# A change to a kernel

A Trainium2 kernel in Tile for eight cores. Each change is traced through the code before it is run; then its result is given, and at the end why.

## The inputs

From the reference program:

~~~python
D_MODEL = 1024
BATCH = 1
SEQ = 256
DEPTH = 2
BLOCK_Q = 128
DIFF_HEADS = 4
DIFF_QK_DIM = 32
DIFF_V_DIM = 64
FOX_HEADS = 6
FOX_HEAD_DIM = 64
MLA_HEADS = 6
MLA_Q_RANK = 256
MLA_KV_RANK = 128
MLA_NOPE_DIM = 64
MLA_ROPE_DIM = 32
MLA_V_DIM = 64
ROPE_THETA = 10000.0
REL_BUCKETS = 32
REL_MAX_DIST = 128
DIFF_WIDTH = DIFF_HEADS * DIFF_V_DIM
FOX_WIDTH = FOX_HEADS * FOX_HEAD_DIM
MLA_WIDTH = MLA_HEADS * MLA_V_DIM
MIX_WIDTH = DIFF_WIDTH + FOX_WIDTH + MLA_WIDTH
IN_SIZES = (
    DIFF_HEADS * 2 * DIFF_QK_DIM,
    DIFF_HEADS * 2 * DIFF_QK_DIM,
    DIFF_WIDTH,
    FOX_WIDTH,
    FOX_WIDTH,
    FOX_WIDTH,
    FOX_HEADS,
    MLA_Q_RANK,
    MLA_KV_RANK,
    MLA_ROPE_DIM,
)
IN_WIDTH = sum(IN_SIZES)
IN_OFFSETS = tuple(int(o) for o in np.cumsum(IN_SIZES)[:-1])
D_FF_DENSE = 2816
N_EXPERTS = 8
TOP_K = 2
D_FF_EXPERT = 3584
N_DENSE = (DEPTH + 1) // 2
N_MOE = DEPTH // 2
NORM_EPS = 1e-6
kernel_name = "hymba_style_diff_fox_mla_moe_trunk"
~~~

The reference program's inputs, by name, type and shape, before any split over the cores:

~~~text
x: bfloat16 [1, 256, 1024]
c: bfloat16 [1, 1024]
w_ada: bfloat16 [2, 1024, 6144]
b_ada: bfloat16 [2, 6144]
attn_norm: bfloat16 [2, 1024]
ffn_norm: bfloat16 [2, 1024]
w_in: bfloat16 [2, 1024, 2342]
b_forget: bfloat16 [2, 6]
diff_lambda: bfloat16 [2, 4, 32]
diff_subln: bfloat16 [2, 64]
rel_bias: bfloat16 [32, 4]
mla_q_norm: bfloat16 [2, 256]
mla_kv_norm: bfloat16 [2, 128]
w_uq: bfloat16 [2, 256, 576]
w_ukv: bfloat16 [2, 128, 768]
w_out: bfloat16 [2, 1024, 1024]
ffn_w_gate: bfloat16 [1, 1024, 2816]
ffn_w_up: bfloat16 [1, 1024, 2816]
ffn_w_down: bfloat16 [1, 2816, 1024]
router_w: bfloat16 [1, 1024, 8]
moe_w_gate: bfloat16 [1, 8, 1024, 3584]
moe_w_up: bfloat16 [1, 8, 1024, 3584]
moe_w_down: bfloat16 [1, 8, 3584, 1024]
final_norm: bfloat16 [1024]
~~~

## The kernel

This version passes the check below. Parts that the changes do not touch are left out, as marked.

~~~python
import math
import numpy as np
import ml_dtypes
import concourse.bass as bass
from concourse import mybir
BF = mybir.dt.bfloat16
F32 = mybir.dt.float32
F16 = mybir.dt.float16
FR = mybir.dt.float32r
I32 = mybir.dt.int32
ALU = mybir.AluOpType
ACT = mybir.ActivationFunctionType
AX = mybir.AxisListType
ALL = ("core_a", "core_b", "hbm")
NEG = -1e30
NSLOT = 10
GROUPS = [list(range(8))]
def input_shard_spec():
    return {
        "w_ada": (None, None, ALL),
        "b_ada": (None, ALL),
        "ffn_w_gate": (None, None, ALL),
        "ffn_w_up": (None, None, ALL),
        "ffn_w_down": (None, ALL, None),
        "moe_w_gate": (None, ALL, None, None),
        "moe_w_up": (None, ALL, None, None),
        "moe_w_down": (None, ALL, None, None),
    }
def _bf(a):
    return np.ascontiguousarray(np.asarray(a, dtype=np.float32).astype(ml_dtypes.bfloat16))
def _t5_bucket(n):
    max_exact = 16
    n = np.maximum(n, 0)
    nf = np.maximum(n, 1).astype(np.float32)
    large = max_exact + (np.log(nf / np.float32(max_exact)) / np.float32(math.log(128 / max_exact)) * np.float32(16)).astype(np.int32)
    large = np.minimum(large, 31)
    return np.where(n < max_exact, n, large)
def _constants():
# ... lines 39 to 41 left out
    bf, fp16 = ml_dtypes.bfloat16, np.float16
    tri = (j[:, None] <= j[None, :]).astype(np.float32).reshape(2, 128, 256).transpose(1, 0, 2).reshape(128, 512)
    pr = np.zeros((128, 2, 128), np.float32)
    for col in range(128):
        d = col % 32
        pr[96 + d, 0, col] = 1
        pr[96 + (d + 16) % 32, 1, col] = 1
    c["id16"] = np.ascontiguousarray(np.concatenate([np.eye(128).astype(bf).view(np.uint16), np.eye(128).astype(fp16).view(np.uint16)], axis=1)).view(bf)
    c["c16"] = np.ascontiguousarray(np.concatenate([
        (p[:, None] < p[None, :]).astype(np.float32).astype(bf).view(np.uint16),
        tri.astype(bf).view(np.uint16), pr.reshape(128, 256).astype(bf).view(np.uint16)], axis=1)).view(bf)
    oh = np.zeros((8, 128, 288), np.float32)
    u = np.arange(288)
    w = np.arange(285)
# ... lines 56 to 67 left out
    cs, sn = np.cos(ang), np.sin(ang) * sign
    sc = np.zeros((128, 4), np.float32)
    sc[:, 0] = np.where(p < 64, 0.0, -(96 ** -0.5))
    sc[:, 1] = np.where(p < 64, -0.125, 0.0)
    bones = (p[:, None] // 64 == p[None, :] // 64).astype(np.float32)
    rep = np.zeros((128, 128), np.float32)
    rep[:32] = p[None, :] % 32 == np.arange(32)[:, None]
    m4 = np.broadcast_to((p[:, None] // 32 == np.arange(4)[None, :])[:, None, :], (128, 2, 4)).reshape(128, 8)
    c["c32"] = np.ascontiguousarray(np.concatenate([
        cs, sn, np.broadcast_to(j.astype(np.float32), (128, 256)), bones, rep, sc, m4], axis=1).astype(np.float32))
    c["pc32"] = np.ascontiguousarray(np.concatenate([
        np.concatenate([cs[:, 32 * r:32 * r + 32], sn[:, 32 * r:32 * r + 32],
                        np.broadcast_to((np.arange(8) == r).astype(np.float32), (128, 8))], axis=1) for r in range(8)], axis=0).astype(np.float32))
    return c
def kernel(tc, ins, outs):
    nc = tc.nc
    V, S, G, T, Y = nc.vector, nc.scalar, nc.gpsimd, nc.tensor, nc.sync
    con = {k: nc.inline_tensor(v, name="c_" + k) for k, v in _constants().items()}
# ... lines 86 to 88 left out
    cp = es.enter_context(tc.sbuf_pool(name="const", bufs=1))
    mp = es.enter_context(tc.sbuf_pool(name="wts", bufs=1))
    ap_ = es.enter_context(tc.sbuf_pool(name="act", bufs=1))
    ps = es.enter_context(tc.psum_pool(name="ps", bufs=1))
    S.preload_act_table_set("natural_log_exp_and_others")
    pid = Y.partition_id()
    def bc(ap, axis, n):
        a = ap.unsqueeze(axis)
        shp = list(a.shape)
        shp[axis] = n
        return a.to_broadcast(shp)
    def psum(shape, tag, bufs, dt=F32):
        return ps.tile(shape, dt, tag=tag, bufs=bufs, name="p_" + tag)
    def act(shape, dt, tag, bufs=1, name=None):
        return ap_.tile(shape, dt, tag=tag, bufs=bufs, name=name or tag)
    def order(i, prev):
        tc.add_manual_dep(i.ins, prev.ins.name, mybir.DependencyInfo(mybir.DependencyClass.NoSync, mybir.DependencyReason.DATA), reason="order")
        return i
    gates = []
    def load(dst, src, slow=False, eng=Y):
        d = eng.dma_start(out=dst, in_=src, allow_slow_non_contiguous=True) if slow else eng.dma_start(out=dst, in_=src)
        for g in gates[-1:]:
            tc.add_manual_dep(d.ins, g.ins.name, mybir.DependencyInfo(mybir.DependencyClass.Sync, mybir.DependencyReason.DATA), reason="pace")
        return d
    def wtile(shape, name):
        return mp.tile(shape, BF, tag="mw", bufs=NSLOT, name=name)
    rows = cp.tile([60, 128], BF, name="rows")
    rowsb = cp.tile([8, 128], BF, name="rowsb")
    load(rows[0:8, :], ins["c"].rearrange("o (k p) -> (o k) p", p=128), eng=S)
    id16 = cp.tile([128, 256], BF, name="id16")
    load(id16[:], con["id16"][:, :])
    ident, identh = id16[:, 0:128], id16[:, 128:256].bitcast(F16)
    xall = act([128, 2, 1024], BF, "hT", name="xall")
    load(xall[:], ins["x"][0].rearrange("(b p) f -> p b f", p=128))
    load(rows[48:60, :], ins["b_ada"].rearrange("l (j p) -> (l j) p", p=128), eng=S)
    load(rows[8:24, :], ins["attn_norm"].rearrange("l (k p) -> (l k) p", p=128), eng=S)
    load(rows[24:40, :], ins["ffn_norm"].rearrange("l (k p) -> (l k) p", p=128), eng=S)
    load(rows[40:48, :], ins["final_norm"].rearrange("(k p) -> k p", p=128), eng=S)
    relb = cp.tile([128, 4], BF, name="relb")
    for g in range(4):
        load(relb[32 * g:32 * g + 32, :], ins["rel_bias"][:, :], slow=True, eng=S)
    wada = {}
    def load_ada(l):
        wada[l] = []
        for hf in range(2):
            w = wtile([128, 4, 768], f"wada{l}{hf}")
            load(w[:], ins["w_ada"][l, hf * 512:(hf + 1) * 512].rearrange("(k p) f -> p k f", p=128))
            wada[l].append(w)
# ... lines 137 to 141 left out
    def load_win(l):
        src = ins["w_in"][l].rearrange("(k p) c -> p k c", p=128)
        wi = wtile([128, 8, 384], f"wi{l}")
        for i, o in enumerate((offA, offB, offC)):
            load(wi[:, :, i * 128:(i + 1) * 128], src[:, :, bass.ds(o, 128)])
        wff = cp.tile([128, 8, 6], BF, name=f"wff{l}")
        load(wff[:], src[:, :, 1920:1926], slow=True)
        return dict(wi=wi, wff=wff)
    def load_mla(l):
        uq = act([128, 2, 576], BF, "uq")
        load(uq[:], ins["w_uq"][l].rearrange("(k p) c -> p k c", p=128))
        ukv = act([128, 768], BF, "ukv")
        load(ukv[:], ins["w_ukv"][l])
        return dict(uq=uq, ukv=ukv)
    def load_wo(l):
        wo = []
        for hf in (1, 0):
            w = wtile([128, 4, 1024], f"wo{l}{hf}")
            load(w[:], ins["w_out"][l, hf * 512:(hf + 1) * 512].rearrange("(k p) c -> p k c", p=128))
            wo.insert(0, w)
        return dict(wo=wo)
    L = [{}, {}]
# ... lines 164 to 166 left out
    cT = cp.tile([128, 8], F32, name="cT")
    V.tensor_copy(cT[:], prow[:])
    csg = cp.tile([128, 8], F32, name="csg")
# ... lines 170 to 173 left out
    cact = cp.tile([128, 8, 2], F16, name="cact")
# ... lines 175 to 178 left out
    vec = cp.tile([128, 68], F32, name="vec")
    V.tensor_copy(vec[:, 0:60], pvec[:])
    mods, As = {}, {}
    def mod_own(l):
        pm = psum([128, 6, 2], "sm", 1)
        for k in range(8):
            for j in range(6):
                T.matmul(pm[:, j, :], wada[l][k // 4][:, k % 4, j * 128:(j + 1) * 128], cact[:, k, :],
                         start=k + j == 0, stop=k == 7, skip_group_check=True)
        mm = cp.tile([128, 6], F32, name=f"mod_own{l}")
        V.tensor_tensor(mm[:], pm[:, :, 0], vec[:, 48 + 6 * l:54 + 6 * l], ALU.add)
        V.tensor_tensor(mm[:], mm[:], pm[:, :, 1], ALU.add)
        return mm, cp.tile([128, 8, 6], F32, name=f"mod{l}")
    def mod_done(l, every):
        mods[l] = every[:].rearrange("p r j -> p (r j)").rearrange("p (c k) -> p c k", k=8)
        for i, (cs, g0) in enumerate(((1, 8 + 8 * l), (4, 24 + 8 * l))):
            a = cp.tile([128, 8], F32, name=f"A{l}{i}")
            V.scalar_tensor_tensor(a[:], mods[l][:, cs, :], 1.0, vec[:, g0:g0 + 8], ALU.add, ALU.mult)
            As[l, i] = a
# ... lines 198 to 200 left out
        cc.wait_inc(cc.sems[0], inc, acquire=[every0[:]])
    mod_done(0, every0)
    ones = cp.tile([128, 128], F32, name="ones")
    V.memset(ones[:], 1.0)
    onesb = cp.tile([128, 128], BF, name="onesb")
    V.memset(onesb[:], 1.0)
    onesr = cp.tile([128, 128], FR, name="onesr")
    V.tensor_copy(onesr[:], ones[:])
    eps = cp.tile([128, 1], F32, name="eps")
    V.memset(eps[:], 1e-6)
    qq = cp.tile([128, 13 * 256], F16, name="qq")
    G.memset(qq[:], 0.0)
    q4 = qq[:].rearrange("p (s a b t) -> p s a b t", s=13, a=2, b=4)
    pts = []
    sq0 = act([128, 8, 256], FR, "kk", name="sq0")
    for g in range(2):
        pt = psum([128, 4, 256], "big", 3, BF)
        for kk in range(4):
# ... lines 219 to 229 left out
    for g in range(2):
        V.tensor_tensor(xr[:, 4 * g:4 * g + 4, :], pts[g][:], bc(rs0[:], 1, 4), ALU.mult)
    gates.append(cc.last_trigger)
    pc16 = cp.tile([128, 544], BF, name="pc16")
    load(pc16[:], con["pc16"][bass.ds(pid * 128, 128), :])
    oht, maskt = pc16[:, 0:288], pc16[:, 288:544]
    L[0].update(load_mla(0))
    load(rowsb[0:4, :], ins["mla_q_norm"].rearrange("l (k p) -> (l k) p", p=128))
    load(rowsb[4:6, :], ins["mla_kv_norm"][:, :])
    for hh in range(2):
        load(rowsb[6:8, hh * 64:(hh + 1) * 64], ins["diff_subln"][:, :])
    bfg = cp.tile([128, 2, 6], BF, name="bfg")
    load(bfg[:], ins["b_forget"][:, :].unsqueeze(0).to_broadcast([128, 2, 6]), slow=True)
    xin = act([32, 1024], BF, "th", 2, name="xin")
    load(xin[:], ins["x"][0, bass.ds(pid * 32, 32), :])
    c16 = cp.tile([128, 896], BF, name="c16")
    load(c16[:], con["c16"][:, :])
    stri, tri, perm = c16[:, 0:128], c16[:, 128:640], c16[:, 640:896]
    c32 = cp.tile([128, 1036], F32, name="c32")
    load(c32[:], con["c32"][:, :])
    rope, iota, bones, repm, scales, m4 = c32[:, 0:512], c32[:, 512:768], c32[:, 768:896], c32[:, 896:1024], c32[:, 1024:1028], c32[:, 1028:1036]
    pc32 = cp.tile([128, 72], F32, name="pc32")
    load(pc32[:], con["pc32"][bass.ds(pid * 128, 128), :])
    ropeq, ownsel = pc32[:, 0:64].rearrange("p (a t) -> p a t", a=2), pc32[:, 64:72]
    dl = cp.tile([128, 2, 4, 32], BF, name="dl")
    load(dl[:], ins["diff_lambda"][:, :, :].unsqueeze(0).to_broadcast([128, 2, 4, 32]), slow=True)
    split_last = [None]
    def split(hi, lo, src):
        split_last[0] = S.copy(hi, src)
        V.tensor_tensor(lo, src, hi, ALU.subtract)
    hc0 = act([128, 2, 8, 256], F16, "hc", name="hc0")
    for k in range(8):
        h32 = act([128, 256], F32, "h32", 3)
        A, B = As[0, 0][:, k:k + 1], mods[0][:, 0, k:k + 1]
# ... lines 264 to 266 left out
        else:
            S.activation(h32[:], xr[:, k, :], ACT.Identity, scale=A, bias=B)
            S.copy(hc0[:, 0, k, :], h32[:])
        V.tensor_tensor(hc0[:, 1, k, :], h32[:], hc0[:, 0, k, :], ALU.subtract)
    relp = cp.tile([128, 156], BF, name="relp")
    V.memset(relp[:], 0.0)
    for g in range(4):
        V.tensor_copy(relp[32 * g:32 * g + 32, 28 + g:156].rearrange("p (h j) -> p h j", j=32)[:, :, 0] if g == 0 else
                      relp[32 * g:32 * g + 32, 28 + g:28 + g + 97:32], relb[32 * g:32 * g + 32, :])
    dbias = cp.tile([128, 256], F32, name="dbias")
    def rel_table():
        pb = psum([128, 256], "acc", 2)
        for m in range(8):
            T.matmul(pb[:], relp[:, 28 - 4 * m:156 - 4 * m], oht[:, 28 - 4 * m:284 - 4 * m], start=m == 0, stop=False)
        T.matmul(pb[:], ident, maskt, start=False, stop=True)
        V.tensor_scalar(dbias[:], pb[:], 32 ** 0.5, None, ALU.mult)
    def own_x():
        pt = psum([128, 8, 32], "tp", 2, BF)
        for k in range(8):
            T.transpose(pt[:, k, :], xin[:, k * 128:(k + 1) * 128], ident[0:32, 0:32])
        x = act([128, 8, 32], F32, "xT", 2)
        V.tensor_copy(x[:], pt[:])
        return x
    def rstd(x):
        sq = act([128, 8, 32], F32, "sqx")
        V.tensor_tensor(sq[:], x[:], x[:], ALU.mult)
        sr = act([128, 32], F32, "sqr")
        V.tensor_reduce(sr[:], sq[:].rearrange("p k t -> p t k"), AX.X, ALU.add)
        pr = psum([128, 32], "sm", 1)
        T.matmul(pr[:], ones[:], sr[:], start=True, stop=True)
        r = act([128, 32], F32, "rsx")
        S.activation(r[:], pr[:], ACT.Ln, bias=eps[:], scale=1.0 / 1024)
        S.activation(r[:], r[:], ACT.Exp, scale=-0.5)
        return r
    def norm_pair(x, A, B):
        r = rstd(x)
        t1 = act([128, 8, 32], F32, "nm1")
        V.tensor_tensor(t1[:], x[:], bc(A[:], 2, 32), ALU.mult)
        V.tensor_tensor(t1[:], t1[:], bc(r[:], 1, 8), ALU.mult)
        V.tensor_tensor(t1[:], t1[:], bc(B, 2, 32), ALU.add)
        hp = act([128, 2, 8, 32], F16, "nmhp")
        split(hp[:, 0], hp[:, 1], t1[:])
        return hp
    def gather_h(h, n):
        hT = act([128, 8, n, 8, 32], F16, "hT")
        with tc.collective(replica_groups=GROUPS, shared_outs=[hT[:]], sems=1) as cc:
            inc = cc.remote_dma_broadcast_einops(hT[:].rearrange("p r a k t -> p r (a k t)"), h[:, 0:n].rearrange("p a k t -> p (a k t)"),
                                                 remote_sem=cc.sems[0], repeat="R p f -> S p R f")
            cc.wait_inc(cc.sems[0], inc, acquire=[hT[:]])
        return hT
    def token_order(hT, n):
        hc = act([128, n, 8, 256], F16, "hc")
        for a in range(n):
            for i in range(2):
                V.tensor_copy(hc[:, a, 4 * i:4 * i + 4, :].rearrange("p k (r t) -> p r k t", r=8), hT[:, :, a, 4 * i:4 * i + 4, :])
        return hc
    def residual(pr, x, g):
        t1 = act([128, 8, 32], F32, "nm1")
        V.tensor_tensor(t1[:], pr[:], bc(g, 2, 32), ALU.mult)
        xn = act([128, 8, 32], F32, "xT", 2)
        V.tensor_tensor(xn[:], x[:], t1[:], ALU.add)
        return xn
    def late_vec():
        pv = psum([128, 8], "tp", 2, BF)
        T.transpose(pv[:], rowsb[:], ident[0:8, 0:8])
        V.tensor_copy(vec[:, 60:68], pv[:])
    def prep(l):
# ... lines 334 to 338 left out
        for k in range(2):
            g = vec[:, 60 + 2 * l + k:61 + 2 * l + k]
            def hv(a, lo, c, o=0, n=None):
                return uqp[:, k, a, lo:lo + 6 * c].rearrange("p (h c) -> p h c", h=6)[:, :, o:o + (n or c)]
            for lo, c, o, n, s0 in ((0, 64, 0, 64, 0), (384, 32, 0, 32, 64), (576, 32, 0, 16, 80), (576, 32, 16, 16, 64)):
                src = uqv[:, k, :, s0:s0 + n]
                S.activation(hv(0, lo, c, o, n), src, ACT.Copy, scale=g)
                V.scalar_tensor_tensor(hv(1, lo, c, o, n), src, g, hv(0, lo, c, o, n), ALU.mult, ALU.subtract)
        ukvg = act([128, 2, 6, 64], BF, "ukvg")
        G.tensor_copy(ukvg[:].rearrange("p a h c -> p h a c"), ukv[:].rearrange("p (h a c) -> p h a c", h=6, a=2))
        lam_init = 0.8 - 0.6 * math.exp(-0.3 * l)
        lp = cp.tile([128, 2, 32], F32, name=f"lp{l}")
        dlv = dl[:, l].rearrange("p (a b) d -> p a b d", b=2)
        V.tensor_tensor(lp[:], dlv[:, :, 0, :], dlv[:, :, 1, :], ALU.mult)
        le = cp.tile([128, 2], F32, name=f"le{l}")
        V.tensor_reduce(le[:], lp[:], AX.X, ALU.add)
        S.activation(le[:], le[:], ACT.Exp)
        nlam = cp.tile([128, 1], F32, name=f"nlam{l}")
        V.tensor_tensor(nlam[:], le[:, 1:2], le[:, 0:1], ALU.subtract)
        V.tensor_scalar(nlam[:], nlam[:], -lam_init, None, ALU.add)
        subg = cp.tile([128, 1], F32, name=f"subg{l}")
        V.tensor_scalar(subg[:], vec[:, 66 + l:67 + l], 1.0 - lam_init, None, ALU.mult)
        w.update(uqp=uqp, ukvg=ukvg, nlam=nlam, subg=subg)
    def attention(l, x, hc, hT, after_exchange):
        w = L[l]
        wi = w["wi"]
        rhs = (lambda a, k: hc[:, a, k, :]) if hT is None else (lambda a, k: hT[:, :, a, k, :])
        qs = act([128, 8, 2, 32], F16, "qs")
# ... lines 367 to 369 left out
        def mmA(k):
            for a in range(2):
                T.matmul(pA[:], wi[:, k, 0:128], rhs(a, k), start=k + a == 0, stop=k + a == 8)
        def mmB(k):
            for a in range(2):
                T.matmul(pB[:], wi[:, k, 128:256], rhs(a, k), start=k + a == 0, stop=k + a == 8)
        def mmC(k):
            for a in range(2):
                for b in range(2):
                    T.matmul(pC[:, b * 128:(b + 1) * 128], hc[:, a, k, b * 128:(b + 1) * 128], wi[:, k, 256:384],
                             start=k + a + b == 0, stop=k + a == 8, skip_group_check=True)
# ... lines 381 to 396 left out
        kk = act([128, 8, 2, 256], F16, "kk")
        vv = act([128, 8, 2, 256], F16, "vv")
        with tc.collective(replica_groups=GROUPS, shared_outs=[qT[:], kk[:], vv[:]], sems=3) as cc:
# ... lines 400 to 405 left out
            cc.wait_inc(cc.sems[0], i1, acquire=[qT[:]])
            cc.wait_inc(cc.sems[1], i2, acquire=[kk[:]])
            cc.wait_inc(cc.sems[2], i3, acquire=[vv[:]])
        gates.append(cc.last_trigger)
# ... lines 410 to 427 left out
        lhx = act([128, 2, 2, 8, 32], F16, "lhx")
        G.tensor_copy(lhx[:].rearrange("p a b h t -> p (a b h) t"), bc(lh[:].rearrange("p a b h -> p (a b h)"), 2, 32))
        after_exchange()
        for mm in range(2):
# ... lines 432 to 441 left out
        def pr3(s, kf):
            q = [q4[:, s, a].rearrange("p b t -> p (b t)") for a in range(2)]
            return [(q[0], kf(0)), (q[0], kf(1)), (q[1], kf(0))]
        def K(r):
            return lambda a: kk[:, r, a, :]
        def Kn(i):
            return lambda a: kn[:, i, a, :]
        def Kr(a):
            return kr[:, a, :]
        triv = tri.rearrange("p (b k) -> p b k", b=2)
        def dec(h0):
            return [(lhx[:, a, b, h0:h0 + 4, :].rearrange("p h t -> p (h t)"), triv[:, b, :]) for a in range(2) for b in range(2)]
        def scores(g):
            sp = psum([128, 256], "big", 3)
            for i, (a, b) in enumerate(g):
                T.matmul(sp[:], a, b, start=i == 0, stop=i == len(g) - 1)
            return sp
# ... lines 459 to 462 left out
        for i, (o, c0, c1) in enumerate(((0, 0, 128), (0, 128, 256), (0, 256, 384), (384, 0, 128), (384, 128, 256), (576, 0, 128), (576, 128, 256))):
# ... lines 464 to 503 left out
        for n, (r0, c0, sl, b0) in enumerate(((0, 0, 10, 2), (32, 0, 10, 3), (64, 0, 11, 0), (96, 0, 11, 1), (0, 1, 12, 2), (32, 1, 12, 3))):
            rw_ = slice(r0, r0 + 32)
            (V.tensor_copy if n % 3 else G.tensor_copy)(q4[rw_, sl, :, b0, :], qx[rw_, 3 + c0])
        krt = act([128, 2, 256], F32, "krt")
# ... lines 508 to 529 left out
        pp = [None]
        nmm = [0]
        def out_proj(ks):
            if pp[0] is None:
                pp[0] = psum([128, 8, 32], "big", 3)
            for k in ks:
                for f in range(8):
                    for a in range(2):
                        T.matmul(pp[0][:, f, :], w["wo"][k // 4][:, k % 4, f * 128:(f + 1) * 128], mg[:, k, a, :],
                                 start=nmm[0] == 0, stop=nmm[0] >= 112, skip_group_check=True)
                        nmm[0] += 1
# ... lines 541 to 605 left out
        pp = pp[0]
        return residual(pp, x, mods[l][:, 2, :])
    def exchange_sum(halves, x, g, extra=None):
        n = halves[0].shape[2]
        recv = [act([128, 8, n, 128], F16, "hc" if i else "hT", name=f"recv{i}") for i in range(2)]
        souts = [r[:] for r in recv] + ([extra[1][:]] if extra else [])
        with tc.collective(replica_groups=GROUPS, shared_outs=souts, sems=2 + bool(extra)) as cc:
            if extra:
                i0 = cc.remote_dma_broadcast_einops(extra[1][:], extra[0][:], remote_sem=cc.sems[2], repeat="R p f -> S p R f")
            incs = [cc.remote_dma_broadcast_einops(recv[i][:].rearrange("p r a f -> p r (a f)"), halves[i].rearrange("p s a f -> p s (a f)"),
                                                   remote_sem=cc.sems[i], rearrange="R p S f -> S p R f") for i in range(2)]
            if extra:
                cc.wait_inc(cc.sems[2], i0, acquire=[extra[1][:]])
            for i in range(2):
                cc.wait_inc(cc.sems[i], incs[i], acquire=[recv[i][:]])
        pr = psum([128, 8, 32], "acc", 2)
        for i in range(2):
            for j in range(8 * n):
                T.matmul(pr[:, 4 * i:4 * i + 4, :].rearrange("p f t -> p (f t)"), identh, recv[i][:, j // n, j % n, :],
                         start=j == 0, stop=j == 8 * n - 1)
        return residual(pr, x, g)
    mchunks = []
    wg_src = ins["moe_w_gate"][0, 0].rearrange("(k p) f -> p k f", p=128)
    wu_src = ins["moe_w_up"][0, 0].rearrange("(k p) f -> p k f", p=128)
    wd_src = ins["moe_w_down"][0, 0].rearrange("(k p) f -> p k f", p=128)
    def load_moe(n):
        for _ in range(n):
            i = len(mchunks)
            if i == 21:
                return
            c, kind = i // 3, i % 3
            if kind == 2:
                t = wtile([128, 4, 1024], "wd")
                load(t[:], wd_src[:, c * 4:(c + 1) * 4, :])
            else:
                t = wtile([128, 8, 512], "wg" if kind == 0 else "wu")
                load(t[:], (wg_src, wu_src)[kind][:, :, c * 512:(c + 1) * 512])
            mchunks.append(t)
    ffn = {}
    def loads0():
        L[0].update(load_wo(0))
        ffn["gu"] = []
        for g, nm in enumerate(("ffn_w_gate", "ffn_w_up")):
            t = wtile([128, 8, 352], f"ffn{g}")
            load(t[:], ins[nm][0].rearrange("(k p) f -> p k f", p=128))
            ffn["gu"].append(t)
        ffn["d"] = wtile([128, 3, 1024], "ffnd")
        load(ffn["d"][:, 0:2, :], ins["ffn_w_down"][0, 0:256].rearrange("(k p) f -> p k f", p=128))
        load(ffn["d"][0:96, 2, :], ins["ffn_w_down"][0, 256:352])
        load_ada(1)
    late_vec()
    rel_table()
    x0 = own_x()
    prep(0)
    xT = attention(0, x0, hc0, None, loads0)
    h = norm_pair(xT, As[0, 1], mods[0][:, 3, :])
    hT = gather_h(h, 2)
    order(S.preload_act_table_set("exp_and_others"), split_last[0])
    actv = act([128, 3, 2, 256], F16, "wT", name="fact")
    for f in range(3):
        n = 128 if f < 2 else 96
        pgu = [psum([128, 256], "big", 3) for _ in range(2)]
        for gi in range(2):
            for k in range(8):
                for a in range(2):
                    mm = T.matmul(pgu[gi][0:n, :], ffn["gu"][gi][:, k, f * 128:f * 128 + n], hT[:, :, a, k, :], start=k + a == 0, stop=k + a == 8)
                    if f + gi + k + a == 0:
# ... lines 673 to 675 left out
                        rw = cp.tile([128, 8, 8], BF, name="rw")
# ... lines 677 to 679 left out
        th = act([128, 256], F32, "th", 2)
        last_tanh = S.activation(th[0:n], pgu[0][0:n], ACT.Tanh, scale=0.5)
# ... lines 682 to 688 left out
    for f in range(8):
        pd = psum([128, 256], "big", 3)
# ... lines 691 to 695 left out
        split(sd[:, :, 0, f % 4, :], sd[:, :, 1, f % 4, :], pd[:].rearrange("p (s t) -> p s t", s=8))
    xT = exchange_sum([sd[:].rearrange("p s a f t -> p s a (f t)") for sd in sends], xT, mods[0][:, 5, :], (mm1, every1))
    mod_done(1, every1)
    def loads1():
        load_moe(5)
    h = norm_pair(xT, As[1, 0], mods[1][:, 0, :])
    hT = gather_h(h, 2)
    xT = attention(1, xT, None, hT, loads1)
    h = norm_pair(xT, As[1, 1], mods[1][:, 3, :])
    pl = psum([32, 8], "sm", 1)
    for k in range(8):
        for a in range(2):
# ... lines 708 to 720 left out
    cmb = act([32, 8], F32, "cmb")
    V.tensor_scalar(cmb[:], lg[:], m8[:, 1:2], e2[:], ALU.is_ge, ALU.mult)
    V.tensor_tensor(cmb[:], cmb[:], ew[:], ALU.mult)
    call = act([32, 8, 8], F32, "call")
    hT = act([128, 8, 256], F16, "hT", name="hTm")
    with tc.collective(replica_groups=GROUPS, shared_outs=[hT[:], call[:]], sems=2) as cc:
        i1 = cc.remote_dma_broadcast_einops(hT[:], h[:, 0].rearrange("p k t -> p (k t)"), remote_sem=cc.sems[0], repeat="R p f -> S p R f")
        i2 = cc.remote_dma_broadcast_einops(call[:], cmb[:], remote_sem=cc.sems[1], repeat="R p f -> S p R f")
        cc.wait_inc(cc.sems[0], i1, acquire=[hT[:]])
        cc.wait_inc(cc.sems[1], i2, acquire=[call[:]])
    gates.append(cc.last_trigger)
    load_moe(21)
    order(S.preload_act_table_set("exp_and_others"), ewi)
    hc = token_order(hT[:].rearrange("p r (a k t) -> p r a k t", a=1, k=8), 1)
# ... lines 735 to 742 left out
    cw = act([128, 2], F32, "cw")
    V.tensor_reduce(cw[:], cws[:].rearrange("p (b r) -> p b r", b=2), AX.X, ALU.add)
    sel = act([128, 2], F32, "sel")
# ... lines 746 to 748 left out
    pp = psum([128, 3], "sm", 1)
# ... lines 750 to 754 left out
    pos = act([128, 2], F32, "pos")
    V.tensor_copy(pos[:], pp[:, 0:2])
    cnt = act([128, 1], I32, "cnt")
    V.tensor_copy(cnt[:], pp[:, 2:3])
    htm = act([128, 2, 8, 128], F16, "kk", name="htm")
    for b in range(2):
        for kk in range(2):
            tp = psum([128, 4, 128], "tp", 2, F16)
            for k2 in range(4):
                T.transpose(tp[:, k2, :], hc[:, 0, kk * 4 + k2, b * 128:(b + 1) * 128], identh)
            (V.tensor_copy if kk else S.copy)(htm[:, b, kk * 4:kk * 4 + 4, :], tp[:])
    FT, CH = 28, 4
    ysend = [act([128, 8, 1, 4, 32], F16, f"ysend{i}") for i in range(2)]
    tanhs = []
    def moe_pass(c0, accumulate):
        C = 128
        P = act([128, 2, C], F16, "P")
        Pw = act([128, 2, C], F16, "Pw")
        for b in range(2):
            V.tensor_scalar(P[:, b, :], iota[:, c0:c0 + C], pos[:, b:b + 1], sel[:, b:b + 1], ALU.is_equal, ALU.mult)
            V.tensor_scalar(Pw[:, b, :], P[:, b, :], cw[:, b:b + 1], None, ALU.mult)
        xg = act([128, 8, C], F16, "lhx", name="xg")
        for k4 in range(2):
            px = psum([128, 4, C], "big", 3)
            for k in range(4):
                for b in range(2):
                    T.matmul(px[:, k, :], htm[:, b, 4 * k4 + k, :], P[:, b, :], start=b == 0, stop=b == 1)
            (V.tensor_copy if k4 else S.copy)(xg[:, 4 * k4:4 * k4 + 4, :], px[:])
        PT = act([128, 2, 128], F16, "PT")
        tp = psum([128, 2, 128], "tp", 2, F16)
        for b in range(2):
            T.transpose(tp[:, b, :], Pw[:, b, :], identh)
        V.tensor_copy(PT[:], tp[:])
        py = [psum([128, 4, C], "acc", 2) for _ in range(2)]
        for c in range(FT // CH):
            if accumulate:
                wgt, wut, wdt = wtile([128, 8, 512], "wg"), wtile([128, 8, 512], "wu"), wtile([128, 4, 1024], "wd")
                Y.dma_start(out=wgt[:], in_=wg_src[:, :, c * 512:(c + 1) * 512])
                Y.dma_start(out=wut[:], in_=wu_src[:, :, c * 512:(c + 1) * 512])
                Y.dma_start(out=wdt[:], in_=wd_src[:, c * 4:(c + 1) * 4, :])
            else:
                wgt, wut, wdt = mchunks[3 * c:3 * c + 3]
            for f in range(CH):
                pgu = psum([128, 2, C], "big", 3)
                for gi, wt in ((0, wgt), (1, wut)):
                    for k in range(8):
                        T.matmul(pgu[:, gi, :], wt[:, k, f * 128:(f + 1) * 128], xg[:, k, :], start=k == 0, stop=k == 7)
                th = act([128, C], F32, "mth", 3)
                tanhs.append(S.activation(th[:], pgu[:, 0, :], ACT.Tanh, scale=0.5))
                V.scalar_tensor_tensor(th[:], th[:], 1.0, pgu[:, 0, :], ALU.add, ALU.mult)
                ac = act([128, C], F16, "mac", 3)
                V.scalar_tensor_tensor(ac[:], th[:], 0.5, pgu[:, 1, :], ALU.mult, ALU.mult)
                fi = c * CH + f
                for ft in range(8):
                    T.matmul(py[ft // 4][:, ft % 4, :], wdt[:, f, ft * 128:(ft + 1) * 128], ac[:],
                             start=fi == 0 and ft % 4 == 0, stop=fi == FT - 1, skip_group_check=True)
        yT = act([128, 8, C], F16, "krt", name="yT")
        ys = act([128, 8, 128], F16, "qs", name="ys")
        for i in range(2):
            (V.tensor_copy if i else S.copy)(yT[:, 4 * i:4 * i + 4, :], py[i][:])
            tp = psum([128, 4, 128], "tp", 2, F16)
            for j in range(4):
                T.transpose(tp[:, j, :], yT[:, 4 * i + j, :], identh)
            (V.tensor_copy if i else S.copy)(ys[:, 4 * i:4 * i + 4, :], tp[:])
            for ft in range(4):
                pd = psum([128, 8, 32], "big", 3)
                T.matmul(pd[:].rearrange("p s t -> p (s t)"), ys[:, 4 * i + ft, :], PT[:].rearrange("p b t -> p (b t)"), start=True, stop=True)
                dst = ysend[i][:, :, 0, ft, :]
                if accumulate:
                    V.tensor_tensor(dst, pd[:], dst, ALU.add)
                else:
                    (V.tensor_copy if ft % 2 else S.copy)(dst, pd[:])
    moe_pass(0, False)
    order(S.preload_act_table_set("natural_log_exp_and_others"), tanhs[-1])
    n_own = nc.values_load(cnt[0:1, 0:1], min_val=0, max_val=256)
    with tc.If(n_own > 128):
        moe_pass(128, True)
    xT = exchange_sum([y[:].rearrange("p s a f t -> p s a (f t)") for y in ysend], xT, mods[1][:, 5, :])
    r = rstd(xT)
    t1 = act([128, 8, 32], F32, "nm1")
    V.tensor_tensor(t1[:], xT[:], bc(vec[:, 40:48], 2, 32), ALU.mult)
# ... lines 836 to 839 left out
        tp = psum([32, 4, 128], "tp", 2, BF)
# ... lines 841 to 843 left out
    ya = mp.tile([32, 8, 512], BF, tag="mw", bufs=NSLOT, name="ya0")
    yb = mp.tile([32, 8, 512], BF, tag="mw", bufs=NSLOT, name="ya1")
# ... lines 846 to 850 left out
    ov = out[0].rearrange("(r t) f -> t r f", r=8)
    for i, t in enumerate(ys_):
        (Y if i else S).dma_start(out=ov[:, :, i * 512:(i + 1) * 512], in_=t[:])
    es.close()
~~~

## The check

Each version is built for the chip and then run in the instruction-level simulator with its race detector on. The run must end, and the outputs must be finite and agree with the reference within bounds. A version can fail by a data race, a semaphore race, a deadlock, NaN or inf, wrong values, a read of memory that it has not written, or a refusal by the build. The simulator fills memory that was never written with NaN and refuses most reads of bytes that still belong to an earlier tile. Tile gives a tile its slot at its first write; tiles of one tag take their slots in the order in which the code first writes them, while other ready work may be reordered; a deadlock over slots is found when the kernel is built. The race detector takes semaphore waits and drains, with what follows from them, as order. Queue order serves between TensorE's matmuls and transposes, except in the row-tile case below; on another engine it does not order a compute instruction's write after an earlier compute instruction's read, whatever the distance. It also counts as data races, when nothing orders them, two engines on one PSUM bank and 32-partition quadrant, reads included; two matmuls from different row tiles of one tiling mode into one bank and quadrant; and two Pool instructions in which different Q7 cores both read or both write the same 16 partitions, the cores being counted from each operand's start partition. A wait on an engine's compute instruction covers its earlier compute instructions. Most reads of SBUF or PSUM bytes last written under another tensor's name are refused, padding included.

## Change 1, to the kernel above

~~~diff
--- before.py
+++ after.py
@@ -14,6 +14,7 @@
 ALL = ("core_a", "core_b", "hbm")
 NEG = -1e30
 NSLOT = 10
+NMO = 8
 GROUPS = [list(range(8))]
 def input_shard_spec():
     return {
@@ -47,8 +48,8 @@
         pr[96 + d, 0, col] = 1
         pr[96 + (d + 16) % 32, 1, col] = 1
     c["id16"] = np.ascontiguousarray(np.concatenate([np.eye(128).astype(bf).view(np.uint16), np.eye(128).astype(fp16).view(np.uint16)], axis=1)).view(bf)
+    c["stri"] = _bf((p[:, None] < p[None, :]).astype(np.float32))
     c["c16"] = np.ascontiguousarray(np.concatenate([
-        (p[:, None] < p[None, :]).astype(np.float32).astype(bf).view(np.uint16),
         tri.astype(bf).view(np.uint16), pr.reshape(128, 256).astype(bf).view(np.uint16)], axis=1)).view(bf)
     oh = np.zeros((8, 128, 288), np.float32)
     u = np.arange(288)
@@ -74,7 +75,8 @@
     rep[:32] = p[None, :] % 32 == np.arange(32)[:, None]
     m4 = np.broadcast_to((p[:, None] // 32 == np.arange(4)[None, :])[:, None, :], (128, 2, 4)).reshape(128, 8)
     c["c32"] = np.ascontiguousarray(np.concatenate([
-        cs, sn, np.broadcast_to(j.astype(np.float32), (128, 256)), bones, rep, sc, m4], axis=1).astype(np.float32))
+        cs, sn, bones, sc], axis=1).astype(np.float32))
+    c["m32"] = np.ascontiguousarray(np.concatenate([np.broadcast_to(j.astype(np.float32), (128, 256)), rep, m4], axis=1).astype(np.float32))
     c["pc32"] = np.ascontiguousarray(np.concatenate([
         np.concatenate([cs[:, 32 * r:32 * r + 32], sn[:, 32 * r:32 * r + 32],
                         np.broadcast_to((np.arange(8) == r).astype(np.float32), (128, 8))], axis=1) for r in range(8)], axis=0).astype(np.float32))
@@ -90,6 +92,8 @@
     mp = es.enter_context(tc.sbuf_pool(name="wts", bufs=1))
     ap_ = es.enter_context(tc.sbuf_pool(name="act", bufs=1))
     ps = es.enter_context(tc.psum_pool(name="ps", bufs=1))
+    scratch = ExitStack()
+    sp_ = [scratch.enter_context(tc.sbuf_pool(name="at", bufs=1))]
     S.preload_act_table_set("natural_log_exp_and_others")
     pid = Y.partition_id()
     def bc(ap, axis, n):
@@ -100,7 +104,9 @@
     def psum(shape, tag, bufs, dt=F32):
         return ps.tile(shape, dt, tag=tag, bufs=bufs, name="p_" + tag)
     def act(shape, dt, tag, bufs=1, name=None):
-        return ap_.tile(shape, dt, tag=tag, bufs=bufs, name=name or tag)
+        return sp_[0].tile(shape, dt, tag=tag, bufs=bufs, name=name or tag)
+    def att(shape, dt, name):
+        return sp_[0].tile(shape, dt, tag=name, bufs=1, name=name)
     def order(i, prev):
         tc.add_manual_dep(i.ins, prev.ins.name, mybir.DependencyInfo(mybir.DependencyClass.NoSync, mybir.DependencyReason.DATA), reason="order")
         return i
@@ -124,7 +130,7 @@
     load(rows[8:24, :], ins["attn_norm"].rearrange("l (k p) -> (l k) p", p=128), eng=S)
     load(rows[24:40, :], ins["ffn_norm"].rearrange("l (k p) -> (l k) p", p=128), eng=S)
     load(rows[40:48, :], ins["final_norm"].rearrange("(k p) -> k p", p=128), eng=S)
-    relb = cp.tile([128, 4], BF, name="relb")
+    relb = att([128, 4], BF, "relb")
     for g in range(4):
         load(relb[32 * g:32 * g + 32, :], ins["rel_bias"][:, :], slow=True, eng=S)
     wada = {}
@@ -144,7 +150,7 @@
         wi = wtile([128, 8, 384], f"wi{l}")
         for i, o in enumerate((offA, offB, offC)):
             load(wi[:, :, i * 128:(i + 1) * 128], src[:, :, bass.ds(o, 128)])
-        wff = cp.tile([128, 8, 6], BF, name=f"wff{l}")
+        wff = att([128, 8, 6], BF, f"wff{l}")
         load(wff[:], src[:, :, 1920:1926], slow=True)
         return dict(wi=wi, wff=wff)
     def load_mla(l):
@@ -208,7 +214,7 @@
     V.tensor_copy(onesr[:], ones[:])
     eps = cp.tile([128, 1], F32, name="eps")
     V.memset(eps[:], 1e-6)
-    qq = cp.tile([128, 13 * 256], F16, name="qq")
+    qq = att([128, 13 * 256], F16, "qq")
     G.memset(qq[:], 0.0)
     q4 = qq[:].rearrange("p (s a b t) -> p s a b t", s=13, a=2, b=4)
     pts = []
@@ -230,7 +236,7 @@
     for g in range(2):
         V.tensor_tensor(xr[:, 4 * g:4 * g + 4, :], pts[g][:], bc(rs0[:], 1, 4), ALU.mult)
     gates.append(cc.last_trigger)
-    pc16 = cp.tile([128, 544], BF, name="pc16")
+    pc16 = att([128, 544], BF, "pc16")
     load(pc16[:], con["pc16"][bass.ds(pid * 128, 128), :])
     oht, maskt = pc16[:, 0:288], pc16[:, 288:544]
     L[0].update(load_mla(0))
@@ -238,20 +244,25 @@
     load(rowsb[4:6, :], ins["mla_kv_norm"][:, :])
     for hh in range(2):
         load(rowsb[6:8, hh * 64:(hh + 1) * 64], ins["diff_subln"][:, :])
-    bfg = cp.tile([128, 2, 6], BF, name="bfg")
+    bfg = att([128, 2, 6], BF, "bfg")
     load(bfg[:], ins["b_forget"][:, :].unsqueeze(0).to_broadcast([128, 2, 6]), slow=True)
     xin = act([32, 1024], BF, "th", 2, name="xin")
     load(xin[:], ins["x"][0, bass.ds(pid * 32, 32), :])
-    c16 = cp.tile([128, 896], BF, name="c16")
+    c16 = att([128, 768], BF, "c16")
     load(c16[:], con["c16"][:, :])
-    stri, tri, perm = c16[:, 0:128], c16[:, 128:640], c16[:, 640:896]
-    c32 = cp.tile([128, 1036], F32, name="c32")
+    tri, perm = c16[:, 0:512], c16[:, 512:768]
+    stri = cp.tile([128, 128], BF, name="stri")
+    load(stri[:], con["stri"][:, :])
+    c32 = att([128, 644], F32, "c32")
     load(c32[:], con["c32"][:, :])
-    rope, iota, bones, repm, scales, m4 = c32[:, 0:512], c32[:, 512:768], c32[:, 768:896], c32[:, 896:1024], c32[:, 1024:1028], c32[:, 1028:1036]
+    rope, bones, scales = c32[:, 0:512], c32[:, 512:640], c32[:, 640:644]
+    m32 = cp.tile([128, 392], F32, name="m32")
+    load(m32[:], con["m32"][:, :])
+    iota, repm, m4 = m32[:, 0:256], m32[:, 256:384], m32[:, 384:392]
     pc32 = cp.tile([128, 72], F32, name="pc32")
     load(pc32[:], con["pc32"][bass.ds(pid * 128, 128), :])
     ropeq, ownsel = pc32[:, 0:64].rearrange("p (a t) -> p a t", a=2), pc32[:, 64:72]
-    dl = cp.tile([128, 2, 4, 32], BF, name="dl")
+    dl = att([128, 2, 4, 32], BF, "dl")
     load(dl[:], ins["diff_lambda"][:, :, :].unsqueeze(0).to_broadcast([128, 2, 4, 32]), slow=True)
     split_last = [None]
     def split(hi, lo, src):
@@ -268,12 +279,12 @@
             S.activation(h32[:], xr[:, k, :], ACT.Identity, scale=A, bias=B)
             S.copy(hc0[:, 0, k, :], h32[:])
         V.tensor_tensor(hc0[:, 1, k, :], h32[:], hc0[:, 0, k, :], ALU.subtract)
-    relp = cp.tile([128, 156], BF, name="relp")
+    relp = att([128, 156], BF, "relp")
     V.memset(relp[:], 0.0)
     for g in range(4):
         V.tensor_copy(relp[32 * g:32 * g + 32, 28 + g:156].rearrange("p (h j) -> p h j", j=32)[:, :, 0] if g == 0 else
                       relp[32 * g:32 * g + 32, 28 + g:28 + g + 97:32], relb[32 * g:32 * g + 32, :])
-    dbias = cp.tile([128, 256], F32, name="dbias")
+    dbias = att([128, 256], F32, "dbias")
     def rel_table():
         pb = psum([128, 256], "acc", 2)
         for m in range(8):
@@ -284,7 +295,7 @@
         pt = psum([128, 8, 32], "tp", 2, BF)
         for k in range(8):
             T.transpose(pt[:, k, :], xin[:, k * 128:(k + 1) * 128], ident[0:32, 0:32])
-        x = act([128, 8, 32], F32, "xT", 2)
+        x = ap_.tile([128, 8, 32], F32, tag="xT", bufs=2, name="x0")
         V.tensor_copy(x[:], pt[:])
         return x
     def rstd(x):
@@ -315,7 +326,7 @@
             cc.wait_inc(cc.sems[0], inc, acquire=[hT[:]])
         return hT
     def token_order(hT, n):
-        hc = act([128, n, 8, 256], F16, "hc")
+        hc = act([128, n, 8, 256], F16, "hc" if n == 2 else "ys")
         for a in range(n):
             for i in range(2):
                 V.tensor_copy(hc[:, a, 4 * i:4 * i + 4, :].rearrange("p k (r t) -> p r k t", r=8), hT[:, :, a, 4 * i:4 * i + 4, :])
@@ -323,7 +334,7 @@
     def residual(pr, x, g):
         t1 = act([128, 8, 32], F32, "nm1")
         V.tensor_tensor(t1[:], pr[:], bc(g, 2, 32), ALU.mult)
-        xn = act([128, 8, 32], F32, "xT", 2)
+        xn = ap_.tile([128, 8, 32], F32, tag="xT", bufs=2, name="xn")
         V.tensor_tensor(xn[:], x[:], t1[:], ALU.add)
         return xn
     def late_vec():
@@ -347,10 +358,10 @@
         ukvg = act([128, 2, 6, 64], BF, "ukvg")
         G.tensor_copy(ukvg[:].rearrange("p a h c -> p h a c"), ukv[:].rearrange("p (h a c) -> p h a c", h=6, a=2))
         lam_init = 0.8 - 0.6 * math.exp(-0.3 * l)
-        lp = cp.tile([128, 2, 32], F32, name=f"lp{l}")
+        lp = att([128, 2, 32], F32, f"lp{l}")
         dlv = dl[:, l].rearrange("p (a b) d -> p a b d", b=2)
         V.tensor_tensor(lp[:], dlv[:, :, 0, :], dlv[:, :, 1, :], ALU.mult)
-        le = cp.tile([128, 2], F32, name=f"le{l}")
+        le = att([128, 2], F32, f"le{l}")
         V.tensor_reduce(le[:], lp[:], AX.X, ALU.add)
         S.activation(le[:], le[:], ACT.Exp)
         nlam = cp.tile([128, 1], F32, name=f"nlam{l}")
@@ -634,6 +645,11 @@
             if i == 21:
                 return
             c, kind = i // 3, i % 3
+            big = NSLOT <= i < NSLOT + NMO
+            def wtile(shape, name):
+                if big:
+                    return sp_[0].tile(shape, BF, tag="mo", bufs=NMO, name=name)
+                return mp.tile(shape, BF, tag="mw", bufs=NSLOT, name=name)
             if kind == 2:
                 t = wtile([128, 4, 1024], "wd")
                 load(t[:], wd_src[:, c * 4:(c + 1) * 4, :])
@@ -697,10 +713,14 @@
     xT = exchange_sum([sd[:].rearrange("p s a f t -> p s a (f t)") for sd in sends], xT, mods[0][:, 5, :], (mm1, every1))
     mod_done(1, every1)
     def loads1():
-        load_moe(5)
+        load_moe(6)
     h = norm_pair(xT, As[1, 0], mods[1][:, 0, :])
     hT = gather_h(h, 2)
     xT = attention(1, xT, None, hT, loads1)
+    scratch.close()
+    moe_scratch = ExitStack()
+    sp_[0] = moe_scratch.enter_context(tc.sbuf_pool(name="moe", bufs=1, reuse_waits="tile"))
+    load_moe(2)
     h = norm_pair(xT, As[1, 1], mods[1][:, 3, :])
     pl = psum([32, 8], "sm", 1)
     for k in range(8):
@@ -721,10 +741,18 @@
     cmb = act([32, 8], F32, "cmb")
     V.tensor_scalar(cmb[:], lg[:], m8[:, 1:2], e2[:], ALU.is_ge, ALU.mult)
     V.tensor_tensor(cmb[:], cmb[:], ew[:], ALU.mult)
+    C = 256
+    gu = [psum([128, 2, C], "big", 3) for _ in range(3)]
+    ths = [act([128, C], F32, f"mth{i}") for i in range(3)]
+    for i in range(3):
+        G.memset(ths[i][:], 0.0)
+        V.memset(gu[i][:], 0.0)
     call = act([32, 8, 8], F32, "call")
-    hT = act([128, 8, 256], F16, "hT", name="hTm")
+    hT = act([128, 8, 256], F16, "yT", name="hTm")
     with tc.collective(replica_groups=GROUPS, shared_outs=[hT[:], call[:]], sems=2) as cc:
         i1 = cc.remote_dma_broadcast_einops(hT[:], h[:, 0].rearrange("p k t -> p (k t)"), remote_sem=cc.sems[0], repeat="R p f -> S p R f")
+        gates.append(cc.last_trigger)
+        load_moe(1)
         i2 = cc.remote_dma_broadcast_einops(call[:], cmb[:], remote_sem=cc.sems[1], repeat="R p f -> S p R f")
         cc.wait_inc(cc.sems[0], i1, acquire=[hT[:]])
         cc.wait_inc(cc.sems[1], i2, acquire=[call[:]])
@@ -755,8 +783,8 @@
     pos = act([128, 2], F32, "pos")
     V.tensor_copy(pos[:], pp[:, 0:2])
     cnt = act([128, 1], I32, "cnt")
-    V.tensor_copy(cnt[:], pp[:, 2:3])
-    htm = act([128, 2, 8, 128], F16, "kk", name="htm")
+    V.tensor_scalar(cnt[:], pp[:, 2:3], 1.0, None, ALU.max)
+    htm = act([128, 2, 8, 128], F16, "htm")
     for b in range(2):
         for kk in range(2):
             tp = psum([128, 4, 128], "tp", 2, F16)
@@ -765,70 +793,74 @@
             (V.tensor_copy if kk else S.copy)(htm[:, b, kk * 4:kk * 4 + 4, :], tp[:])
     FT, CH = 28, 4
     ysend = [act([128, 8, 1, 4, 32], F16, f"ysend{i}") for i in range(2)]
-    tanhs = []
-    def moe_pass(c0, accumulate):
-        C = 128
-        P = act([128, 2, C], F16, "P")
-        Pw = act([128, 2, C], F16, "Pw")
+    shp = {}
+    for E, eng in ((T, mybir.EngineType.PE), (S, mybir.EngineType.Activation), (V, mybir.EngineType.DVE)):
+        n_own = nc.values_load(cnt[0:1, 0:1], engines=[eng], min_val=1, max_val=256)
+        shp[E] = [E.shape_register(0)]
+        if E is not T:
+            shp[E].append(E.shape_register(1))
+        shp[E].append(E.move_shape(shp[E][:], [[(1, n_own)], [(1, n_own), (C, 2)]][:len(shp[E])]))
+    def dyn(E, fn, out, in_, k=0):
+        r = shp[E][k]
+        return order(fn(out.shape_from_register(r), in_.shape_from_register(r)), shp[E][-1])
+    def acopy(o, i):
+        return S.activation(o, i, ACT.Copy)
+    def mm(out, w, x, start, stop):
+        r = shp[T][0]
+        return order(T.matmul(out.shape_from_register(r), w, x.shape_from_register(r), start=start, stop=stop, skip_group_check=True), shp[T][-1])
+    P = act([128, 2, C], BF, "P")
+    Pw = act([128, 2, C], F16, "Pw")
+    for b in range(2):
+        V.tensor_scalar(P[:, b, :], iota[:], pos[:, b:b + 1], sel[:, b:b + 1], ALU.is_equal, ALU.mult)
+    xg = act([128, 8, C], BF, "xg")
+    yT = act([128, 8, C], F16, "yT", name="yT")
+    G.memset(yT[:], 0.0)
+    for k2 in range(4):
+        px = gu[k2 % 3]
+        for k in range(2):
+            for b in range(2):
+                mm(px[:, k, :], htm[:, b, 2 * k2 + k, :], P[:, b, :], k + b == 0, b == 1)
+        E = V if k2 % 2 else S
+        dyn(E, V.tensor_copy if k2 % 2 else acopy, xg[:, 2 * k2:2 * k2 + 2, :], px[:], 1)
+    for b in range(2):
+        V.tensor_scalar(Pw[:, b, :], P[:, b, :], cw[:, b:b + 1], None, ALU.mult)
+    PT = act([128, 2, 2, 128], F16, "PT")
+    tp = psum([128, 2, 2, 128], "sm", 1, F16)
+    for hf in range(2):
         for b in range(2):
-            V.tensor_scalar(P[:, b, :], iota[:, c0:c0 + C], pos[:, b:b + 1], sel[:, b:b + 1], ALU.is_equal, ALU.mult)
-            V.tensor_scalar(Pw[:, b, :], P[:, b, :], cw[:, b:b + 1], None, ALU.mult)
-        xg = act([128, 8, C], F16, "lhx", name="xg")
-        for k4 in range(2):
-            px = psum([128, 4, C], "big", 3)
-            for k in range(4):
-                for b in range(2):
-                    T.matmul(px[:, k, :], htm[:, b, 4 * k4 + k, :], P[:, b, :], start=b == 0, stop=b == 1)
-            (V.tensor_copy if k4 else S.copy)(xg[:, 4 * k4:4 * k4 + 4, :], px[:])
-        PT = act([128, 2, 128], F16, "PT")
-        tp = psum([128, 2, 128], "tp", 2, F16)
-        for b in range(2):
-            T.transpose(tp[:, b, :], Pw[:, b, :], identh)
-        V.tensor_copy(PT[:], tp[:])
-        py = [psum([128, 4, C], "acc", 2) for _ in range(2)]
-        for c in range(FT // CH):
-            if accumulate:
-                wgt, wut, wdt = wtile([128, 8, 512], "wg"), wtile([128, 8, 512], "wu"), wtile([128, 4, 1024], "wd")
-                Y.dma_start(out=wgt[:], in_=wg_src[:, :, c * 512:(c + 1) * 512])
-                Y.dma_start(out=wut[:], in_=wu_src[:, :, c * 512:(c + 1) * 512])
-                Y.dma_start(out=wdt[:], in_=wd_src[:, c * 4:(c + 1) * 4, :])
-            else:
-                wgt, wut, wdt = mchunks[3 * c:3 * c + 3]
-            for f in range(CH):
-                pgu = psum([128, 2, C], "big", 3)
-                for gi, wt in ((0, wgt), (1, wut)):
-                    for k in range(8):
-                        T.matmul(pgu[:, gi, :], wt[:, k, f * 128:(f + 1) * 128], xg[:, k, :], start=k == 0, stop=k == 7)
-                th = act([128, C], F32, "mth", 3)
-                tanhs.append(S.activation(th[:], pgu[:, 0, :], ACT.Tanh, scale=0.5))
-                V.scalar_tensor_tensor(th[:], th[:], 1.0, pgu[:, 0, :], ALU.add, ALU.mult)
-                ac = act([128, C], F16, "mac", 3)
-                V.scalar_tensor_tensor(ac[:], th[:], 0.5, pgu[:, 1, :], ALU.mult, ALU.mult)
-                fi = c * CH + f
-                for ft in range(8):
-                    T.matmul(py[ft // 4][:, ft % 4, :], wdt[:, f, ft * 128:(ft + 1) * 128], ac[:],
-                             start=fi == 0 and ft % 4 == 0, stop=fi == FT - 1, skip_group_check=True)
-        yT = act([128, 8, C], F16, "krt", name="yT")
-        ys = act([128, 8, 128], F16, "qs", name="ys")
-        for i in range(2):
-            (V.tensor_copy if i else S.copy)(yT[:, 4 * i:4 * i + 4, :], py[i][:])
-            tp = psum([128, 4, 128], "tp", 2, F16)
+            T.transpose(tp[:, hf, b, :], Pw[:, b, hf * 128:(hf + 1) * 128], identh)
+    V.tensor_copy(PT[:], tp[:])
+    py = [psum([128, 2, C], ("acc", "tp")[i // 2], 2) for i in range(4)]
+    for c in range(FT // CH):
+        wgt, wut, wdt = mchunks[3 * c:3 * c + 3]
+        for f in range(CH):
+            pgu, th = gu[(c * CH + f) % 3], ths[(c * CH + f) % 3]
+            for gi, wt in ((0, wgt), (1, wut)):
+                for k in range(8):
+                    mm(pgu[:, gi, :], wt[:, k, f * 128:(f + 1) * 128], xg[:, k, :], gi + k == 0, k == 7)
+            last_tanh = dyn(S, lambda o, i: S.activation(o, i, ACT.Tanh, scale=0.5), th[:], pgu[:, 0, :])
+            V.scalar_tensor_tensor(th[:], th[:], 1.0, pgu[:, 0, :], ALU.add, ALU.mult)
+            ac = act([128, C], BF, "mac", 3)
+            V.scalar_tensor_tensor(ac[:], th[:], 0.5, pgu[:, 1, :], ALU.mult, ALU.mult)
+            fi = c * CH + f
+            for ft in range(8):
+                mm(py[ft // 2][:, ft % 2, :], wdt[:, f, ft * 128:(ft + 1) * 128], ac[:], fi == 0 and ft % 2 == 0, fi == FT - 1)
+    order(S.preload_act_table_set("natural_log_exp_and_others"), last_tanh)
+    ys = act([128, 2, 8, 128], F16, "ys", name="ys")
+    for i in range(4):
+        E = V if i % 2 else S
+        dyn(E, V.tensor_copy if i % 2 else acopy, yT[:, 2 * i:2 * i + 2, :], py[i][:], 1)
+    for i in range(2):
+        tp = psum([128, 2, 4, 128], "tp", 2, F16)
+        for hf in range(2):
             for j in range(4):
-                T.transpose(tp[:, j, :], yT[:, 4 * i + j, :], identh)
-            (V.tensor_copy if i else S.copy)(ys[:, 4 * i:4 * i + 4, :], tp[:])
-            for ft in range(4):
-                pd = psum([128, 8, 32], "big", 3)
-                T.matmul(pd[:].rearrange("p s t -> p (s t)"), ys[:, 4 * i + ft, :], PT[:].rearrange("p b t -> p (b t)"), start=True, stop=True)
-                dst = ysend[i][:, :, 0, ft, :]
-                if accumulate:
-                    V.tensor_tensor(dst, pd[:], dst, ALU.add)
-                else:
-                    (V.tensor_copy if ft % 2 else S.copy)(dst, pd[:])
-    moe_pass(0, False)
-    order(S.preload_act_table_set("natural_log_exp_and_others"), tanhs[-1])
-    n_own = nc.values_load(cnt[0:1, 0:1], min_val=0, max_val=256)
-    with tc.If(n_own > 128):
-        moe_pass(128, True)
+                T.transpose(tp[:, hf, j, :], yT[:, 4 * i + j, hf * 128:(hf + 1) * 128], identh)
+            (V.tensor_copy if hf else S.copy)(ys[:, hf, 4 * i:4 * i + 4, :], tp[:, hf])
+        for ft in range(4):
+            pd = psum([128, 8, 32], "big", 3)
+            for hf in range(2):
+                T.matmul(pd[:].rearrange("p s t -> p (s t)"), ys[:, hf, 4 * i + ft, :], PT[:, hf].rearrange("p b t -> p (b t)"), start=hf == 0, stop=hf == 1)
+            (V.tensor_copy if ft % 2 else S.copy)(ysend[i][:, :, 0, ft, :], pd[:])
     xT = exchange_sum([y[:].rearrange("p s a f t -> p s a (f t)") for y in ysend], xT, mods[1][:, 5, :])
     r = rstd(xT)
     t1 = act([128, 8, 32], F32, "nm1")
@@ -851,4 +883,5 @@
     ov = out[0].rearrange("(r t) f -> t r f", r=8)
     for i, t in enumerate(ys_):
         (Y if i else S).dma_start(out=ov[:, :, i * 512:(i + 1) * 512], in_=t[:])
+    moe_scratch.close()
     es.close()
~~~

### Trace

1. The diff in order.
   - `NMO = 8` is new. `stri` leaves `c16` for its own constant, and `c32` is cut into `c32` and `m32`.
   - A scratch pool "at" is opened. `act` and `att` go through `sp_[0]`; `relb`, `wff`, `qq`, `pc16`, `bfg`, `c16`, `c32`, `dl`, `relp`, `dbias`, `lp` and `le` move into it. Tag `xT` stays in `ap_`.
   - `token_order` uses tag "ys" for n = 1. `load_moe` puts chunks 10..17 in tag "mo".
   - `loads1` loads 6. After attention 1 scratch closes, pool "moe" opens and 2 more load; 1 loads inside the collective.
   - `gu` (3 "big" banks) and `ths` are zeroed. `hTm` takes tag "yT", and `cnt` becomes max(count, 1).
   - The two-pass MoE with `tc.If` becomes one pass with register shapes, C = 256.

2. Constant slices. `c16`: 512 + 256 = 768, with tri 0:512 and perm 512:768. `c32`: 256 + 256 + 128 + 4 = 644, with rope 0:512, bones 512:640 and scales 640:644. `m32`: 256 + 128 + 8 = 392, with iota, repm and m4 at 0, 256 and 384. `pc32` is untouched. All widths match their tiles.

3. Does anything from scratch get read after `scratch.close()`? The MoE part uses `iota`, `stri`, `ownsel`, `identh`, `vec`, `mods`, `As`, `ones`, `eps`, `cw`, `sel` and `xT`. The first group sits in `cp`, `cw` and `sel` are made after the switch, and `xT` is written by `residual` through `ap_`. `h`, `lg`, `cmb` and `call` are allocated after `sp_[0]` is replaced. Lines 708 to 720 and 735 to 754 are partly unseen, but the names printed around them have living owners.

4. Weight slots. Before `loads1`, attention 1 holds wi1, two wo1 tiles and chunks 0 and 1; six more chunks make ten live of 10 once wi1 is freed by its matmuls, which are coded before. The next two, i = 8 and 9, come after attention 1, so wo1 can be freed by matmuls already coded, and they fill the ten. i = 10..17 satisfy `NSLOT <= i < NSLOT + NMO`, eight tiles for eight "mo" slots. i = 18, 19, 20 return to "mw" and wait for chunks 0, 1, 2, all read at c = 0. Do c = 0's matmuls need anything queued on Y behind those loads? They need `xg`, `wgt`, `wut` and `wdt` of c = 0, all loaded earlier, and `cnt`, which PE, ACT and DVE load for themselves. No cycle follows.

5. The load inside the collective gets a Sync edge from `cc.last_trigger`, read after the first broadcast rather than after the block. It writes `mo` slot bytes, not `hT` or `call`. The edge points backward to an instruction already made, if the property is set at that point; the printed code shows no such earlier read.

6. Space. "mo" is 8 × 8192 = 64 KiB and "mw" 80 KiB. The moe tiles htm, xg, yT, ys (4 KiB each), ysend and recv (2 KiB each), P, Pw, PT, three mth and the norm tiles come to about 35 KiB, and the constants are some KiB. The sum is near 190 KiB of about 208, with scratch's region reused. The attention phase holds the same tiles as before, without the MoE ones.

7. PSUM tags: big 3, acc 2, tp 2, sm 1, which is 8 banks. `gu` takes all of "big" until its last read. Printed uses between are `pp` in "sm" and `tp` in "tp"; PT's transposes also use "sm" (2·2·128·2 B = 1 KiB). Unseen lines 735 to 742 could name another tag. `py` takes acc, acc, tp, tp. The later `tp` tiles come after the four `py` copies, and `pd` comes after `gu`'s last reader. No held slot is awaited by its own holder.

8. Accumulation bits. In `gu`, start is at gi + k == 0, which clears the 2 KiB bank. At gi = 1, k = 0 the bits of columns 256.. are clear, so the write overwrites, as the Trainium skill's PSUM page describes for a matmul without `first_mm`. `px`: k = 1, b = 0 meets clear bits too. `py`: at fi = 0, ft even clears and ft odd overwrites the other half; at fi = 1..27 every matmul adds. One group is never cleared by another midway.

9. Columns beyond n_own, taking n_own = 70. `mm` writes columns 0..69 and 256..325 of `gu`. `V.scalar_tensor_tensor` reads all 256 columns of `th` and `pgu`. Are 70..255 written? `V.memset(gu[i][:], 0.0)` and `G.memset(ths[i][:], 0.0)` wrote them under the same tiles. First trip: (0 + 1)·0 = 0 goes back to `th`, and `ac` is 0 there. At trip 14 and at trip 27 the same holds, since Tanh touches only 0..69. `V.memset` leaves the bits alone, but no matmul reaches those columns.

10. `xg` columns 70..255 stay unwritten. The only reader is `x.shape_from_register(r)` in `mm`, with count n_own. `py` beyond 70 is likewise read only through register 1, `[(1, n_own), (C, 2)]`: step 256 matches both `py` and `yT`. `yT` is fully read by transposes, and `G.memset(yT[:], 0.0)` supplies zeros. That memset takes `hTm`'s slot; `hTm`'s printed reader is `token_order`, and the slot wait covers it. For n_own = 256 all columns are written.

11. Do the registers hold values before use? Each `dyn` and `mm` is ordered behind its own engine's `move_shape` by a NoSync edge, and the registers are never rewritten. T has one register, S and V two; `[...][:len(shp[E])]` gives 1 and 2 shapes. k = 1 is asked only of S and V. With count 0 the max makes n_own 1, and `P` is zero through `sel`.

12. Values. Token at pos p in 0..255: `P` selects it and `Pw` weights it. `PT[:, hf]` holds rows hf·128.., and `ys[:, hf]` the same positions, columns hf·128.. of `yT`. The `pd` sum over hf gives start at 0 and stop at 1, which equals the old two-pass sum. `xg` and `ac` narrow from fp16 to bf16, a relative error of about 2^-9 against bf16 weights, after routing is decided. `Pw` and `identh` are both F16 and so is `tp`.

13. Engine legality. G touches only SBUF (`ths`, `yT`), and PSUM is zeroed by V in fp32. Each V instruction has one PSUM input. The final preload follows `last_tanh`, and Copy is in every set.

14. No fault follows from the printed lines. The riskiest new access is the full-width V read of `gu` and `ths` beyond n_own, closed by the two memsets. What remains is builder behaviour: register shapes on matmuls, `last_trigger` read mid-collective, and per-tile reuse of the scratch region by remote writes. The forecast is a pass.

Verdict before the run: it passes the check (chance of passing: 71 in 100).

### Result

The version passed the check.

## Why change 1 passed

A near version read memory that it had not written, or went out of bounds:

~~~text
concourse.bass_interp.WorkerFailure: Worker process crashed during simulation: 1 (exit code 1), 2 (exit code 1), 3 (exit code 1), 4 (exit code 1), 5 (exit code 1), 6 (exit code 1), 7 (exit code 1)
Worker 1 raised RuntimeError: Attempt to read data for sbuf tensor mth_2295 (id: 282) accessed memory that's potentially conflicting with
- w0_1718 (line 107, id: 203)
- vm_1719 (line 107, id: 204)
~~~

From that version to this one:

~~~diff
--- before.py
+++ after.py
@@ -742,4 +742,10 @@
     V.tensor_scalar(cmb[:], lg[:], m8[:, 1:2], e2[:], ALU.is_ge, ALU.mult)
     V.tensor_tensor(cmb[:], cmb[:], ew[:], ALU.mult)
+    C = 256
+    gu = [psum([128, 2, C], "big", 3) for _ in range(3)]
+    ths = [act([128, C], F32, f"mth{i}") for i in range(3)]
+    for i in range(3):
+        G.memset(ths[i][:], 0.0)
+        V.memset(gu[i][:], 0.0)
     call = act([32, 8, 8], F32, "call")
     hT = act([128, 8, 256], F16, "yT", name="hTm")
@@ -788,5 +794,4 @@
     FT, CH = 28, 4
     ysend = [act([128, 8, 1, 4, 32], F16, f"ysend{i}") for i in range(2)]
-    C = 256
     shp = {}
     for E, eng in ((T, mybir.EngineType.PE), (S, mybir.EngineType.Activation), (V, mybir.EngineType.DVE)):
@@ -812,5 +817,5 @@
     G.memset(yT[:], 0.0)
     for k2 in range(4):
-        px = psum([128, 2, C], "big", 3)
+        px = gu[k2 % 3]
         for k in range(2):
             for b in range(2):
@@ -830,9 +835,8 @@
         wgt, wut, wdt = mchunks[3 * c:3 * c + 3]
         for f in range(CH):
-            pgu = psum([128, 2, C], "big", 3)
+            pgu, th = gu[(c * CH + f) % 3], ths[(c * CH + f) % 3]
             for gi, wt in ((0, wgt), (1, wut)):
                 for k in range(8):
                     mm(pgu[:, gi, :], wt[:, k, f * 128:(f + 1) * 128], xg[:, k, :], gi + k == 0, k == 7)
-            th = act([128, C], F32, "mth", 3)
             last_tanh = dyn(S, lambda o, i: S.activation(o, i, ACT.Tanh, scale=0.5), th[:], pgu[:, 0, :])
             V.scalar_tensor_tensor(th[:], th[:], 1.0, pgu[:, 0, :], ALU.add, ALU.mult)
~~~

The place most easily broken is the vector work that runs wider than the register-shaped writes. `mm` and the Tanh in `dyn` write only `n_own` columns of `pgu` and `th`. `V.scalar_tensor_tensor(th[:], th[:], 1.0, pgu[:, 0, :], ALU.add, ALU.mult)` and the one that makes `ac` read all 256. The checker's rule, from the message and the statement of the check, is that most reads of bytes last written under another tensor's name are refused.

The near version took `th = act([128, C], F32, "mth", 3)` anew in each trip, so its first writer was the short Tanh. The columns past `n_own` still belonged to `w0` and `vm`, and worker 1 stopped at the read of `mth_2295`.

This version allocates `gu` and `ths` once, fills them with `G.memset(ths[i][:], 0.0)` and `V.memset(gu[i][:], 0.0)`, and indexes the same tiles in every trip through `gu[(c * CH + f) % 3], ths[(c * CH + f) % 3]`. The tail is therefore owned and zero. Each trip rewrites the tail of `th` with (0 + 1)·0 = 0, and the tail of `gu` stays zero. `px = gu[k2 % 3]` keeps the name in PSUM too. `yT` has its own memset for the same need.

The trace in hindsight. The forecast was right. Step 9 decided it, with step 10 for `yT`.

One sentence of step 13 is false as written: "Each V instruction has one PSUM input". The `V.memset` has none and the SBUF-only products have none. The true fact is at most one, which is what the rule asks.

Step 6's "about 35 KiB" is a little low, since its list leaves out `mac`, `yo`, `call` and small tiles: htm, xg, yT and ys are 16 KiB, ysend and recv 8, three mth 3, P, Pw and PT 3, `mac` 1.5, which is 31.5 before the norm tiles, `yo` (2 KiB), `call` and the small ones.

Step 14's three doubts, register shapes on matmuls, `last_trigger` read inside the collective and reuse of the scratch region, are settled for the checker; a chip was not run.

To carry over. When an instruction's extent becomes a runtime count while its consumers keep the full width, check that one fixed tile was fully written under its own name before the first short write, in SBUF and in PSUM alike.
